# Loading the scan phase's rotation tables in slices, with staged waits on the Vector engine

A Trainium2 kernel in raw Bass, reviewed for correctness before it was run.

## The reference

~~~python
import math
import jax, jax.numpy as jnp
from jax import lax
import numpy as np
D_MODEL = 1024
BATCH = 1
SEQ = 128
DEPTH = 1
DEC_BATCH = 1
DEC_SEQ = 512
PAST_LEN = 128
GRID_W = 64
EPS = 1e-6
D_A = D_MODEL // 4
NH_A = 4
HD_A = D_A // NH_A
CHUNK = 128
D_B = D_MODEL // 2
HD_B = 64
NH_B = D_B // HD_B
NA_WIN_R = 8
NA_WIN_C = 16
ATTN_SCALE = HD_B ** -0.5
D_C = D_MODEL - D_A - D_B
SSM_CH = 16
SSM_G = D_C // SSM_CH
SSM_P = 64
DT_MIN = 0.001
DT_MAX = 0.1
D_IN = 2 * D_A + 3 * D_B + D_C
IN_SPLITS = (2 * D_A, 2 * D_A + D_B, 2 * D_A + 2 * D_B, 2 * D_A + 3 * D_B)
N_EXPERTS = 64
TOP_K = 8
N_EXP_GROUPS = 8
TOPK_GROUPS = 4
D_EXPERT = 256
D_SHARED = 256
ROUTE_SCALE = 2.5
MOE_BLOCK = 128
kernel_name = 'hybrid_prefix_diffusion_step'
def _rmsnorm(x, g):
    x32 = x.astype(jnp.float32)
    y = x32 * lax.rsqrt(jnp.mean(x32 * x32, axis=-1, keepdims=True) + EPS)
    return (y * g.astype(jnp.float32)).astype(x.dtype)
def _chunk_mlp(pa, sgu_g, w_sp, b_sp):
    b_, l_, _ = pa.shape
    z = jax.nn.gelu(pa)
    u, v = z[..., :D_A], z[..., D_A:]
    v32 = v.astype(jnp.float32)
    mu = jnp.mean(v32, axis=-1, keepdims=True)
    var = jnp.mean(jnp.square(v32 - mu), axis=-1, keepdims=True)
    v = ((v32 - mu) * lax.rsqrt(var + EPS) * sgu_g.astype(jnp.float32)).astype(pa.dtype)
    v = v.reshape(b_, l_ // CHUNK, CHUNK, NH_A, HD_A)
    s = jnp.einsum('hij,bnjhd->bnihd', w_sp, v) + b_sp.T[:, :, None]
    return u * s.reshape(b_, l_, D_A)
def _ctx_attn(q, k, v):
    b_, l_ = q.shape[:2]
    qb = q.reshape(b_, l_ // CHUNK, CHUNK, NH_B, HD_B).transpose(1, 0, 2, 3, 4)
    def block(qi):
        s = jnp.einsum('bqhd,bkhd->bhqk', qi, k).astype(jnp.float32) * ATTN_SCALE
        pr = jax.nn.softmax(s, axis=-1).astype(v.dtype)
        return jnp.einsum('bhqk,bkhd->bqhd', pr, v)
    o = lax.map(block, qb)
    return o.transpose(1, 0, 2, 3, 4).reshape(b_, l_, D_B)
def _nat_attn(q, k, v, ck, cv, rpb):
    b_, l_ = q.shape[:2]
    rows = l_ // GRID_W
    wr = min(NA_WIN_R, rows)
    qg = q.reshape(b_, rows, GRID_W, NH_B, HD_B)
    kg = k.reshape(b_, rows, GRID_W, NH_B, HD_B)
    vg = v.reshape(b_, rows, GRID_W, NH_B, HD_B)
    cols = jnp.arange(GRID_W)
    col_start = jnp.clip(cols - NA_WIN_C // 2, 0, GRID_W - NA_WIN_C)
    col_idx = col_start[:, None] + jnp.arange(NA_WIN_C)[None, :]
    col_off = col_idx - cols[:, None] + (NA_WIN_C - 1)
    n_win = wr * NA_WIN_C
    def row_fn(r):
        rs = jnp.clip(r - wr // 2, 0, rows - wr)
        q_r = lax.dynamic_index_in_dim(qg, r, axis=1, keepdims=False)
        k_win = lax.dynamic_slice_in_dim(kg, rs, wr, axis=1)[:, :, col_idx]
        v_win = lax.dynamic_slice_in_dim(vg, rs, wr, axis=1)[:, :, col_idx]
        row_off = rs + jnp.arange(wr) - r + (NA_WIN_R - 1)
        bias = rpb[:, row_off][:, :, col_off].transpose(0, 2, 1, 3)
        s_win = (jnp.einsum('bchd,bwcjhd->bhcwj', q_r, k_win).astype(jnp.float32) * ATTN_SCALE
                 + bias.astype(jnp.float32)[None])
        s_ctx = jnp.einsum('bchd,blhd->bhcl', q_r, ck).astype(jnp.float32) * ATTN_SCALE
        s = jnp.concatenate([s_win.reshape(b_, NH_B, GRID_W, n_win), s_ctx], axis=-1)
        pr = jax.nn.softmax(s, axis=-1).astype(v.dtype)
        p_win = pr[..., :n_win].reshape(b_, NH_B, GRID_W, wr, NA_WIN_C)
        p_ctx = pr[..., n_win:]
        return (jnp.einsum('bhcwj,bwcjhd->bchd', p_win, v_win)
                + jnp.einsum('bhcl,blhd->bchd', p_ctx, cv))
    o = lax.map(row_fn, jnp.arange(rows))
    return o.transpose(1, 0, 2, 3, 4).reshape(b_, l_, D_B)
def _lin_combine(e1, e2):
    a1, b1 = e1
    a2, b2 = e2
    return a1 * a2, a2 * b1 + b2
def _diag_scan(a, bu, h0):
    bu = bu.at[:, 0].add(a * h0)
    a_full = jnp.broadcast_to(a, bu.shape)
    _, h = lax.associative_scan(_lin_combine, (a_full, bu), axis=1)
    return h
def _s5(pc, p, h0):
    b_, l_, _ = pc.shape
    f32 = jnp.float32
    u = pc.astype(f32).reshape(b_, l_, SSM_G, SSM_CH)
    lam = lax.complex(p['ssm_a_re'].astype(f32), p['ssm_a_im'].astype(f32))
    dt = jnp.exp(p['ssm_log_dt'].astype(f32))[..., None]
    lam_bar = jnp.exp(lam * dt)
    b_bar = ((lam_bar - 1) / lam)[..., None] * lax.complex(
        p['ssm_b_re'].astype(f32), p['ssm_b_im'].astype(f32))
    c_mat = lax.complex(p['ssm_c_re'].astype(f32), p['ssm_c_im'].astype(f32))
    if h0 is None:
        h0 = jnp.zeros((b_, 2, SSM_G, SSM_P), jnp.complex64)
    uc = u.astype(jnp.complex64)
    h_f = _diag_scan(lam_bar[0], jnp.einsum('blgc,gpc->blgp', uc, b_bar[0]), h0[:, 0])
    h_b = jnp.flip(_diag_scan(lam_bar[1], jnp.flip(jnp.einsum('blgc,gpc->blgp', uc, b_bar[1]), axis=1),
                              h0[:, 1]), axis=1)
    y = (jnp.real(jnp.einsum('blgp,gcp->blgc', h_f, c_mat[0]))
         + jnp.real(jnp.einsum('blgp,gcp->blgc', h_b, c_mat[1]))
         + p['ssm_d'].astype(f32).reshape(SSM_G, SSM_CH) * u)
    y = jax.nn.gelu(y.reshape(b_, l_, D_C)).astype(pc.dtype)
    out = y * jax.nn.sigmoid(y @ p['w_glu'] + p['b_glu'])
    h_last = jnp.stack([h_f[:, -1], h_b[:, 0]], axis=1)
    return out, h_last
def _moe(h, p):
    b_, l_, d_ = h.shape
    f32 = jnp.float32
    xf = h.reshape(-1, d_)
    t_ = xf.shape[0]
    scores = jax.nn.sigmoid(xf.astype(f32) @ p['w_router'].astype(f32))
    sel = scores + p['b_router'].astype(f32)
    grp = lax.top_k(sel.reshape(t_, N_EXP_GROUPS, N_EXPERTS // N_EXP_GROUPS), 2)[0].sum(-1)
    gidx = lax.top_k(grp, TOPK_GROUPS)[1]
    gmask = jax.nn.one_hot(gidx, N_EXP_GROUPS, dtype=f32).sum(1) > 0
    emask = jnp.repeat(gmask, N_EXPERTS // N_EXP_GROUPS, axis=1)
    _, idx = lax.top_k(jnp.where(emask, sel, -jnp.inf), TOP_K)
    wts = jnp.take_along_axis(scores, idx, axis=1)
    wts = wts / jnp.sum(wts, axis=-1, keepdims=True) * ROUTE_SCALE
    e_flat = idx.reshape(-1)
    tok_flat = jnp.repeat(jnp.arange(t_, dtype=jnp.int32), TOP_K)
    g_flat = wts.reshape(-1)
    order = jnp.argsort(e_flat)
    e_s, tok_s, g_s = e_flat[order], tok_flat[order], g_flat[order]
    counts = jnp.bincount(e_flat, length=N_EXPERTS)
    starts = jnp.cumsum(counts) - counts
    pcounts = (counts + MOE_BLOCK - 1) // MOE_BLOCK * MOE_BLOCK
    pends = jnp.cumsum(pcounts)
    pstarts = pends - pcounts
    dest = pstarts[e_s] + (jnp.arange(t_ * TOP_K) - starts[e_s])
    n_blocks = (t_ * TOP_K + N_EXPERTS * (MOE_BLOCK - 1)) // MOE_BLOCK + 1
    n_pad = n_blocks * MOE_BLOCK
    row_tok = jnp.full((n_pad,), t_, jnp.int32).at[dest].set(tok_s)
    row_gate = jnp.zeros((n_pad,), f32).at[dest].set(g_s)
    blk_exp = jnp.minimum(jnp.searchsorted(pends, jnp.arange(n_blocks) * MOE_BLOCK, side='right'),
                          N_EXPERTS - 1)
    x_pad = jnp.concatenate([xf, jnp.zeros((1, d_), xf.dtype)], axis=0)
    def step(acc, blk):
        toks, gates, e = blk
        xb = x_pad[toks]
        hb = jax.nn.silu(xb @ p['w_e_gate'][e]) * (xb @ p['w_e_up'][e])
        yb = (hb @ p['w_e_down'][e]) * gates[:, None].astype(xb.dtype)
        return acc.at[toks].add(yb), None
    acc, _ = lax.scan(step, jnp.zeros((t_ + 1, d_), xf.dtype),
                      (row_tok.reshape(n_blocks, MOE_BLOCK), row_gate.reshape(n_blocks, MOE_BLOCK), blk_exp))
    shared = (jax.nn.silu(xf @ p['w_s_gate']) * (xf @ p['w_s_up'])) @ p['w_s_down']
    return (acc[:t_] + shared).reshape(b_, l_, d_)
def _layer(x, mod, p, ctx):
    sh1, sc1, g1, sh2, sc2, g2 = jnp.split(mod, 6, axis=-1)
    b_, l_, _ = x.shape
    h = _rmsnorm(x, p['g_pre_mix']) * (1 + sc1) + sh1
    pa, pq, pk, pv, pc = jnp.split(h @ p['w_in'], IN_SPLITS, axis=-1)
    q = pq.reshape(b_, l_, NH_B, HD_B)
    k = pk.reshape(b_, l_, NH_B, HD_B)
    v = pv.reshape(b_, l_, NH_B, HD_B)
    ya = _chunk_mlp(pa, p['sgu_g'], p['w_sp'], p['b_sp'])
    if ctx is None:
        yb = _ctx_attn(q, k, v)
        yc, h_last = _s5(pc, p, None)
        state = (k, v, jnp.real(h_last), jnp.imag(h_last))
    else:
        ck, cv, s_re, s_im = ctx
        yb = _nat_attn(q, k, v, ck, cv, p['rpb'])
        yc, _ = _s5(pc, p, lax.complex(s_re.astype(jnp.float32), s_im.astype(jnp.float32)))
        state = None
    mixed = jnp.concatenate([ya, yb, yc], axis=-1) @ p['w_out']
    x = x + g1 * _rmsnorm(mixed, p['g_post_mix'])
    h = _rmsnorm(x, p['g_pre_ffn']) * (1 + sc2) + sh2
    x = x + g2 * _rmsnorm(_moe(h, p), p['g_post_ffn'])
    return x, state
def setup_inputs(seed: int = 0) -> dict:
    key = jax.random.key(seed)
    ks = iter(jax.random.split(key, 48))
    f32 = jnp.float32
    def nrm(shape, scale):
        return jax.random.normal(next(ks), shape, f32) * scale
    L = DEPTH
    return {
        'x_prompt': nrm((BATCH, SEQ, D_MODEL), 1.0),
        'x_sample': nrm((DEC_BATCH, DEC_SEQ, D_MODEL), 1.0),
        'cache_k': nrm((DEC_BATCH, DEPTH, PAST_LEN, NH_B, HD_B), 1.0),
        'cache_v': nrm((DEC_BATCH, DEPTH, PAST_LEN, NH_B, HD_B), 1.0),
        'state_ssm_re': nrm((DEC_BATCH, DEPTH, 2, SSM_G, SSM_P), 0.1),
        'state_ssm_im': nrm((DEC_BATCH, DEPTH, 2, SSM_G, SSM_P), 0.1),
        'c': nrm((DEC_BATCH, D_MODEL), 1.0),
        'c_ctx': nrm((D_MODEL,), 1.0),
        'g_pre_mix': 1.0 + nrm((L, D_MODEL), 0.02),
        'g_post_mix': 1.0 + nrm((L, D_MODEL), 0.02),
        'g_pre_ffn': 1.0 + nrm((L, D_MODEL), 0.02),
        'g_post_ffn': 1.0 + nrm((L, D_MODEL), 0.02),
        'w_ada': nrm((L, D_MODEL, 6 * D_MODEL), 0.5 * D_MODEL ** -0.5),
        'b_ada': nrm((L, 6 * D_MODEL), 0.02),
        'w_in': nrm((L, D_MODEL, D_IN), D_MODEL ** -0.5),
        'w_out': nrm((L, D_A + D_B + D_C, D_MODEL), (D_A + D_B + D_C) ** -0.5),
        'sgu_g': 1.0 + nrm((L, D_A), 0.02),
        'w_sp': nrm((L, NH_A, CHUNK, CHUNK), CHUNK ** -0.5),
        'b_sp': 1.0 + nrm((L, NH_A, CHUNK), 0.02),
        'rpb': nrm((L, NH_B, 2 * NA_WIN_R - 1, 2 * NA_WIN_C - 1), 0.1),
        'ssm_a_re': -0.5 + nrm((L, 2, SSM_G, SSM_P), 0.01),
        'ssm_a_im': math.pi * jnp.arange(SSM_P, dtype=f32) + nrm((L, 2, SSM_G, SSM_P), 0.01),
        'ssm_log_dt': jax.random.uniform(next(ks), (L, 2, SSM_G), f32, math.log(DT_MIN), math.log(DT_MAX)),
        'ssm_b_re': nrm((L, 2, SSM_G, SSM_P, SSM_CH), (2 * SSM_CH) ** -0.5),
        'ssm_b_im': nrm((L, 2, SSM_G, SSM_P, SSM_CH), (2 * SSM_CH) ** -0.5),
        'ssm_c_re': nrm((L, 2, SSM_G, SSM_CH, SSM_P), SSM_P ** -0.5),
        'ssm_c_im': nrm((L, 2, SSM_G, SSM_CH, SSM_P), SSM_P ** -0.5),
        'ssm_d': nrm((L, D_C), 1.0),
        'w_glu': nrm((L, D_C, D_C), D_C ** -0.5),
        'b_glu': nrm((L, D_C), 0.02),
        'w_router': nrm((L, D_MODEL, N_EXPERTS), D_MODEL ** -0.5),
        'b_router': nrm((L, N_EXPERTS), 0.01),
        'w_e_gate': nrm((L, N_EXPERTS, D_MODEL, D_EXPERT), D_MODEL ** -0.5),
        'w_e_up': nrm((L, N_EXPERTS, D_MODEL, D_EXPERT), D_MODEL ** -0.5),
        'w_e_down': nrm((L, N_EXPERTS, D_EXPERT, D_MODEL), D_EXPERT ** -0.5),
        'w_s_gate': nrm((L, D_MODEL, D_SHARED), D_MODEL ** -0.5),
        'w_s_up': nrm((L, D_MODEL, D_SHARED), D_MODEL ** -0.5),
        'w_s_down': nrm((L, D_SHARED, D_MODEL), D_SHARED ** -0.5),
    }
def reference(x_prompt, x_sample, cache_k, cache_v, state_ssm_re, state_ssm_im, c, c_ctx,
              g_pre_mix, g_post_mix, g_pre_ffn, g_post_ffn, w_ada, b_ada, w_in, w_out,
              sgu_g, w_sp, b_sp, rpb, ssm_a_re, ssm_a_im, ssm_log_dt, ssm_b_re, ssm_b_im,
              ssm_c_re, ssm_c_im, ssm_d, w_glu, b_glu, w_router, b_router,
              w_e_gate, w_e_up, w_e_down, w_s_gate, w_s_up, w_s_down):
    xp = x_prompt
    xs = x_sample
    new_k, new_v, new_re, new_im = [], [], [], []
    for l in range(DEPTH):
        p = {
            'g_pre_mix': g_pre_mix[l], 'g_post_mix': g_post_mix[l],
            'g_pre_ffn': g_pre_ffn[l], 'g_post_ffn': g_post_ffn[l],
            'w_in': w_in[l], 'w_out': w_out[l],
            'sgu_g': sgu_g[l], 'w_sp': w_sp[l], 'b_sp': b_sp[l], 'rpb': rpb[l],
            'ssm_a_re': ssm_a_re[l], 'ssm_a_im': ssm_a_im[l], 'ssm_log_dt': ssm_log_dt[l],
            'ssm_b_re': ssm_b_re[l], 'ssm_b_im': ssm_b_im[l],
            'ssm_c_re': ssm_c_re[l], 'ssm_c_im': ssm_c_im[l], 'ssm_d': ssm_d[l],
            'w_glu': w_glu[l], 'b_glu': b_glu[l],
            'w_router': w_router[l], 'b_router': b_router[l],
            'w_e_gate': w_e_gate[l], 'w_e_up': w_e_up[l], 'w_e_down': w_e_down[l],
            'w_s_gate': w_s_gate[l], 'w_s_up': w_s_up[l], 'w_s_down': w_s_down[l],
        }
        mod_ctx = (jax.nn.silu(c_ctx) @ w_ada[l] + b_ada[l])[None, None, :]
        mod_lat = (jax.nn.silu(c) @ w_ada[l] + b_ada[l])[:, None, :]
        xp, (k_l, v_l, s_re_l, s_im_l) = _layer(xp, mod_ctx, p, None)
        xs, _ = _layer(xs, mod_lat, p, (cache_k[:, l], cache_v[:, l], state_ssm_re[:, l], state_ssm_im[:, l]))
        new_k.append(k_l)
        new_v.append(v_l)
        new_re.append(s_re_l)
        new_im.append(s_im_l)
    return (xp, xs, jnp.stack(new_k, axis=1), jnp.stack(new_v, axis=1),
            jnp.stack(new_re, axis=1), jnp.stack(new_im, axis=1))
_drawn_inputs = setup_inputs
def setup_inputs(seed=0):
    import zlib
    import numpy as np
    out = dict(_drawn_inputs(seed))
    spreads = {}
    factors = {'state_ssm_re': 3.247,
     'state_ssm_im': 3.384,
     'g_pre_mix': 3.064,
     'g_post_mix': 3.498,
     'g_post_ffn': 26.595,
     'sgu_g': 3.042,
     'b_sp': 4.659,
     'rpb': 5.41,
     'ssm_a_re': 21.441,
     'b_glu': 5.482,
     'cache_k': 8.0,
     'cache_v': 8.0}
    for name, (base, spread) in spreads.items():
        noise = np.random.default_rng([zlib.crc32(name.encode()), seed]).standard_normal(out[name].shape)
        drawn = base * np.exp(spread * noise) if base else spread * noise
        out[name] = __import__('jax').numpy.asarray(drawn.astype(out[name].dtype))
    for name, factor in factors.items():
        out[name] = (out[name] * factor).astype(out[name].dtype)
    return out
~~~

## The kernel before

This version passed the check below.

Parts that the change does not touch are left out, as marked.

~~~python
from contextlib import ExitStack
import numpy as np
import concourse.bass as bass
from concourse import mybir
F32 = mybir.dt.float32
BF16 = mybir.dt.bfloat16
I32 = mybir.dt.int32
ALU = mybir.AluOpType
ACT = mybir.ActivationFunctionType
AX = mybir.AxisListType
P = 128
D = 1024
KD = D // P
LAT, CTX = 512, 128
TOK = LAT + CTX
NT = TOK // P
CTX_T = NT - 1
D_A, D_B, D_C = 256, 512, 256
D_IN = 2 * D_A + 3 * D_B + D_C
NH_A = 4
NH, HD = 8, 64
GW, GR = 64, 8
WIN = 16
QC = P // GR
KC = 32
KC0 = [0, 8, 24, 32]
KEYS = GR * KC
KIND = [0, 1, 1, 2]
SHIFT = 16
BW = SHIFT + KC
G, NS, CH = 16, 64, 16
GD = 2 * G
Q = 8
CL, CC = LAT // Q, CTX // Q
NC = CL + CC
SL = CL + 1 + CC + 1
NR = SL - 1
NE, TOPK, NG, TOPG = 64, 8, 8, 4
F = 256
EPS = 1e-6
ROUTE_SCALE = 2.5
U = 4
SB = 64
MAXB = TOK // SB
MAXR = 96
RING = [0, 1, 3, 2]
MAT_RING = [3, 1, 2]
NEXT_BITS = 10
NEXT = 1 << NEXT_BITS
PINNED = 1 << 14
OFF = 32768
NEG = -1e30
TAKEN = -2e30
MASKED = -30000.0
TWO_PI = 2 * np.pi
PI_HI = 6.28125
PI_MID = 0.00193500518798828125
PI_LO = float(TWO_PI - PI_HI - PI_MID)
ROUND = 1.5 * 2.0 ** 23
# ... lines 60 to 71 left out
def project(nc, k, a):
# ... lines 73 to 76 left out
    X = k.mixed_flat.rearrange("p (t n) -> p t n", t=NT)
# ... lines 78 to 103 left out
    BA, BB = sb("BA", [P, GD, CH]), sb("BB", [P, GD, CH])
# ... lines 105 to 111 left out
    A, B = k.ring[3], k.mixed_flat[:, 0:GD * P]
# ... lines 113 to 151 left out
    jobs += [("v", t) for t in range(NT)] + [("pc", t) for t in range(NT)]
    at = {job: n for n, job in enumerate(jobs)}
    NB = 3
    last_of = {("in", 0): ("pa", NT - 1), ("in", 1): ("q", (3, 1)), ("in", 2): ("k", (3, 1)),
# ... lines 156 to 163 left out
    def _(sp):
        for v, c in enumerate((a["c_ctx"].rearrange("(p k) -> p k", k=KD), a["c"][0].rearrange("(p k) -> p k", k=KD))):
            sp.dma_start(cT[:, v, :], c).then_inc(c_in, 16)
        def load(*what):
# ... lines 168 to 183 left out
        def s5_load(dst, src):
            nonlocal n_in
            n_in += 1
            sp.dma_start(dst, src).then_inc(s5_in, 16)
        for i, prm in enumerate((a["ssm_a_re"], a["ssm_a_im"])):
            for h in range(2):
                s5_load(aa[:, i, h * NS:(h + 1) * NS], prm[0].rearrange("d g p -> (d g) p"))
        s5_load(h0s[:, 0:NS], a["state_ssm_re"][0, 0].rearrange("d g p -> (d g) p"))
        s5_load(h0s[:, NS:P], a["state_ssm_im"][0, 0].rearrange("d g p -> (d g) p"))
        s5_load(ldt[:, :], a["ssm_log_dt"][0].rearrange("d g -> (d g)").partition_broadcast(P))
        for tile, pair in ((bre_im, (a["ssm_b_re"], a["ssm_b_im"])), (bim_re, (a["ssm_b_im"], a["ssm_b_re"]))):
            for h, prm in enumerate(pair):
                s5_load(tile[:, h * NS * CH:(h + 1) * NS * CH], prm[0].rearrange("d g p c -> (d g) (p c)"))
        for i, (top, low) in enumerate(((a["ssm_c_re"], a["ssm_c_im"]), (a["ssm_c_im"], a["ssm_c_re"]))):
            for h, prm in enumerate((top, low)):
                s5_load(cc[i][:, :, h * NS:(h + 1) * NS], prm[0].rearrange("d (e g) c p -> (g c) (d e) p", e=2))
        s5_load(dB[:, :], a["ssm_d"][0].partition_broadcast(CH))
# ... lines 201 to 234 left out
        sp.wait_ge(rot_ready, 1)
        sp.dma_start(k.rotD[0], A[:, 0:GD * SL]).then_inc(rot_out, 16)
        sp.dma_start(k.rotD[1], B[:, 0:GD * SL]).then_inc(rot_out, 16)
        sp.wait_ge(acc_ready, at[("ada", 11)] + 1)
        sp.wait_ge(v_sent[0], 48)
# ... lines 240 to 250 left out
    def _(pool):
# ... lines 252 to 280 left out
        def fetch(c):
            part = slice(512 * c, 512 * c + 512)
            pool.dma_start(brow[:, c % 2, :], a["b_ada"][0][part].partition_broadcast(2)).then_inc(row_in[c % 2], 16)
            if c // 2 in group_gain:
                half = slice((c % 2) * 512, (c % 2) * 512 + 512)
                pool.dma_start(grow[:, c % 2, :], group_gain[c // 2][0][half].partition_broadcast(2)).then_inc(row_in[c % 2], 16)
        sent = [0, 0]
# ... lines 288 to 307 left out
    def _(act):
# ... lines 309 to 328 left out
        act.activation(rms[:, :], ss[:, :], ACT.Sqrt, bias=k.eps[:, :], scale=1.0 / D).then_inc(rms_done, 1)
        for n, (kind, i) in enumerate(jobs):
            src = bank[n % NB]
            if (kind, i) == ("pa", 3):
# ... lines 333 to 360 left out
            elif kind in "qk":
                j, part = i
                dst = k.qT if kind == "q" else k.kT
                tok = slice(0, LAT) if part == 0 else slice(LAT, TOK)
                dst, src = dst[:, j, tok], src[:, 0:(LAT, CTX)[part]]
                if kind == "q" and part == 0:
# ... lines 367 to 391 left out
    def _(dve):
# ... lines 393 to 404 left out
        dve.wait_ge(acc_taken, at[("xT", (NT - 1, 1))] + 1)
        for vec, tok in ((1, slice(0, LAT)), (0, slice(LAT, TOK))):
            for kk in range(KD):
                ts(hT[:, kk, tok], hT[:, kk, tok], modT[:, 1, kk, vec:vec + 1], modT[:, 0, kk, vec:vec + 1],
# ... lines 409 to 431 left out
        dve.wait_ge(c_t, 1)
        for i, dst in enumerate((C1, C2)):
            src = bank[6 - i][:, 0:4 * P] if i == 0 else bank[4][:, 0:4 * P]
            src = src.rearrange("p (g c) -> p g c", c=CH)
# ... lines 436 to 489 left out
        def matrix(powers_r, powers_i, m1, m2, op):
            for d in range(2):
                g = slice(d * G, (d + 1) * G)
                w = slice(d * G * P, (d + 1) * G * P)
                va, vb = (z.rearrange("p (g s c) -> p s g c", g=G, c=CH) for z in (A[:, w], B[:, w]))
                shape = [P, Q, G, CH]
# ... lines 496 to 520 left out
        dve.wait_ge(mat_out, 48)
        cosT, sinT = (z[:, 0:GD * SL].rearrange("p (g i) -> p g i", i=SL) for z in (A, B))
        spare = [z[:, GD * SL:GD * (SL + CL // 2)] for z in (A, B)]
        dve.memset(cosT[:, :, 0:1], 1.0)
        v(dve.memset(sinT[:, :, 0:1], 0.0))
        n = 1
        while n <= CL:
# ... lines 528 to 530 left out
            t0_, t1_ = (x[:, 0:GD * m].rearrange("p (g i) -> p g i", i=m) for x in spare)
            c_lo, s_lo, c_hi, s_hi = cosT[:, :, 0:m], sinT[:, :, 0:m], cosT[:, :, n:n + m], sinT[:, :, n:n + m]
            tt(t0_, c_lo, br, ALU.mult)
            v(tt(t1_, s_lo, bi, ALU.mult))
# ... lines 535 to 540 left out
            n *= 2
        cp(cosT[:, :, CL + 1:SL], cosT[:, :, 0:CC + 1])
        cp(sinT[:, :, CL + 1:SL], sinT[:, :, 0:CC + 1]).then_inc(rot_ready, 1)
        gate = slice(D_A, 2 * D_A)
        dve.wait_ge(acc_taken, at[("pa", NT - 1)] + 1)
        for t in range(NT):
# ... lines 547 to 585 left out
    def _(pe):
# ... lines 587 to 607 left out
        def turned_sum(c):
            pe.wait_ge(acc_taken, at[("ada", c)] + 1)
            g, lane = c // 2, slice(64 * (c % 2), 64 * (c % 2) + 64)
            for kk in range(KD):
                col = (g * KD + kk) * 2
# ... lines 613 to 635 left out
        for t in range(NT):
            if t == 2:
# ... lines 638 to 647 left out
                last.then_inc(b_t, 1)
                for i, out in enumerate((bank[6], bank[4])):
                    for q in range(4):
                        last = pe.transpose(out[:, q * P:(q + 1) * P], cc[i][:, q, :], ident[:, :])
# ... lines 652 to 676 left out
        def s5_kernels(g0):
            if g0 == 0:
                pe.wait_ge(XT_taken, GD // 4)
            for g in range(g0, g0 + G // 4):
                col = slice(g * CH, (g + 1) * CH)
                pe.matmul(bank[5][:, col], lhsT=A[:, g * P:(g + 1) * P], rhs=C1[:, g, :], start=True, stop=True)
                b = G + g
# ... lines 684 to 765 left out
def attend(nc, k, a):
# ... lines 767 to 770 left out
    NKEY = KEYS + P
# ... lines 772 to 784 left out
    NU = len(units)
    lanes = [slice(0, HD), slice(HD, P)]
    block = scope.enter_context(nc.Block())
    def keys(u):
# ... lines 789 to 804 left out
    def _(pool):
        for hp in range(NH // 2):
            if hp >= 2:
                pool.wait_ge(bias_used, 4 * (hp - 1))
            for x in range(2):
                rows = skew[:, 2 * hp + x, :].rearrange("p (r j) -> p r j", j=BW)
                for kind, off in enumerate((SHIFT, SHIFT - QC // 2, SHIFT - QC)):
                    ins = pool.tensor_tensor(bias[hp % 2][:, x, kind, :].rearrange("p (r j) -> p r j", j=KC),
                                             rows[:, :, off:off + KC],
# ... lines 814 to 818 left out
            act.wait_ge(max_ready, u + 1)
            if u >= 2:
                act.wait_ge(t_ready, u - 1)
            for x in range(2):
                last = act.activation(prob[u % 2][:, x, 0:keys(u)], both(u)[:, x, :], ACT.Exp, bias=nmax[:, u % 2, x:x + 1],
                                      accum_out=psum_[:, u % 2, x:x + 1])
            last.then_inc(exp_ready, 1)
        def transposed(u):
            act.wait_ge(t_ready, u + 1)
            if u >= 2:
                act.wait_ge(o_ready, u - 1)
            act.activation(pT[u % 2][:, :, 0:keys(u)], psum[:, 4:6, 0:keys(u)], ACT.Copy).then_inc(pT_ready, 1)
        def out(u):
            hp, t = units[u]
            act.wait_ge(o_ready, u + 1)
            dst = k.mixedT[:, 2 + hp, :]
            dst = dst[:, LAT:TOK] if t is None else query_columns(dst[:, 0:LAT], t)
            src = bank[6 + u % 2][:, 0:P]
            act.activation(dst, src if t is None else src.rearrange("p (r c) -> p r c", c=QC), ACT.Copy).then_inc(o_taken, 1)
        def gated(n):
            act.wait_ge(ya_t, n + 1)
            if n < 2:
                act.activation(k.mixedT[:, n, 0:LAT], bank[n], ACT.Copy).then_inc(ya_taken, 1)
            else:
                act.activation(k.mixedT[:, 0:2, LAT:TOK], bank[0][:, 0:2 * P].rearrange("p (c n) -> p c n", c=2),
                               ACT.Copy).then_inc(ya_taken, 1)
        exps(0)
        for u in range(NU):
            if u + 1 < NU:
                exps(u + 1)
            if u == NU - 1:
                gated(0)
                gated(1)
            if u >= 2:
                out(u - 2)
            transposed(u)
        out(NU - 2)
        gated(2)
        out(NU - 1)
    @block.vector
    def _(dve):
        v = k.dve_chain.on(dve)
        tt, cp = dve.tensor_tensor, dve.tensor_copy
        def top(u):
            hp, t = units[u]
            dve.wait_ge(s_ready, u + 1)
            s = both(u)
            if t is not None:
                dve.wait_ge(bias_ready, hp + 1)
                tt(s[:, :, 0:KEYS], s[:, :, 0:KEYS], bias[hp % 2][:, :, KIND[t], :], ALU.add).then_inc(bias_used, 1)
                dve.wait_ge(bias_used, 4 * hp + t + 1)
            dve.tensor_reduce(nmax[:, u % 2, :], s, axis=AX.X, op=ALU.max, negate=True).then_inc(max_ready, 1)
        def norm(u):
            dve.wait_ge(exp_ready, u + 1)
            v(dve.reciprocal(pinv[:, u % 2, :], psum_[:, u % 2, :]))
            p = prob[u % 2][:, :, 0:keys(u)]
            tt(p, p, pinv[:, u % 2, :].unsqueeze(2).to_broadcast([P, 2, keys(u)]), ALU.mult).then_inc(prob_ready, 1)
        top(0)
        top(1)
        for u in range(NU):
            norm(u)
            if u + 2 < NU:
                top(u + 2)
    @block.tensor
    def _(pe):
        def scores(u):
            hp, t = units[u]
            if u >= 2:
                pe.wait_ge(exp_ready, u - 1)
            s = both(u)
            spans = [(0, P)] if t is None else [(0, KEYS), (KEYS, NKEY)]
            for n, (lo, hi) in enumerate(spans):
                for x, lane in enumerate(lanes):
                    q, kk = k.qT[lane, hp, :], k.kT[lane, hp, :]
                    if t is None:
                        q, kk = q[:, LAT:TOK], kk[:, LAT:TOK]
                    else:
                        q = q[:, t * P:(t + 1) * P]
                        kk = ckT[lane, hp, :] if n else \
                            kk[:, 0:LAT].rearrange("p (r c) -> p r c", c=GW)[:, :, KC0[t]:KC0[t] + KC]
                    last = pe.matmul(s[:, x, lo:hi], lhsT=q, rhs=kk, start=True, stop=True)
            last.then_inc(s_ready, 1)
        def turn(u):
            pe.wait_ge(prob_ready, u + 1)
            if u >= 1:
                pe.wait_ge(pT_ready, u)
            for x in range(2):
                for n in range(keys(u) // P):
                    last = pe.transpose(bank[4 + x][:, n * P:(n + 1) * P], prob[u % 2][:, x, n * P:(n + 1) * P], ident[:, :])
            last.then_inc(t_ready, 1)
        def values(u):
            hp, t = units[u]
            pe.wait_ge(pT_ready, u + 1)
            if u >= 2:
                pe.wait_ge(o_taken, u - 1)
            if t == 0 and hp == 0:
                pe.wait_ge(v_in, 16 * 16)
            vals = [k.vctx] if t is None else [Vw[:, t, 0, :], Vw[:, t, 1, :], cvs]
            for n, val in enumerate(vals):
                for x, lane in enumerate(lanes):
                    last = pe.matmul(bank[6 + u % 2][lane, 0:P], lhsT=val[:, (2 * hp + x) * HD:(2 * hp + x + 1) * HD],
                                     rhs=pT[u % 2][:, x, n * P:(n + 1) * P], start=(n == 0), stop=(n == len(vals) - 1))
            last.then_inc(o_ready, 1)
        def gated(n):
            if n < 2:
                for t in range(4):
                    last = pe.transpose(bank[n][:, t * P:(t + 1) * P], k.z[:, t, n * P:(n + 1) * P], ident[:, :])
            else:
                for c in range(2):
                    last = pe.transpose(bank[0][:, c * P:(c + 1) * P], k.z[:, CTX_T, c * P:(c + 1) * P], ident[:, :])
            last.then_inc(ya_t, 1)
        scores(0)
        scores(1)
        for u in range(NU):
            if u + 2 < NU:
                scores(u + 2)
            if u == NU - 1:
                gated(0)
                gated(1)
            turn(u)
            if u >= 1:
                values(u - 1)
        pe.wait_ge(ya_taken, 1)
        gated(2)
        values(NU - 1)
    scope.close()
    k.clear_sems()
def scan(nc, k, a):
    bank, ident, ring = k.bank, k.ident, k.ring
    scope = ExitStack()
    sem = k.scoped_sem(scope)
    sb = k.scoped(scope)
    XT, Wc, Ws = (ring[i][:, :] for i in MAT_RING)
    near = k.near
    cosT, sinT, decay = sb("cosT", [P, GD, SL]), sb("sinT", [P, GD, SL]), sb("decay", [P, GD, SL])
    Uf, Ub = sb("Uf", [P, G, SL]), sb("Ub", [P, G, SL])
    vin, turned, H = ([sb(f"{n}{i}", [P, 4, SL]) for i in range(2)] for n in ("vin", "turned", "H"))
    cH, sH = ([sb(f"{n}{i}", [P, G, SL]) for i in range(2)] for n in ("cH", "sH"))
    yb = sb("yb", [P, G * P])
    y2 = sb("y2", [P, Q, D_C])
    yT, sg = k.hT[:, 0:2, :], k.hT[:, 2, :]
    wg = sb("wg", [P, 2, D_C])
    bg = sb("bg", [P, 2])
    fin = sb("fin", [G, 2, P])
    st = sb("st", [G, 2, 2, NS])
    mats_in, near_in = k.mats_in, k.near_in
    rot_in, glu_in = sem("rot_in"), sem("glu_in")
    u_zero, u_t, u_taken = sem("u_zero"), sem("u_t"), sem("u_taken")
    V_ready, V_taken, vin_ready, H_ready, cs_ready = sem("V_ready"), sem("V_taken"), sem("vin_ready"), sem("H_ready"), sem("cs_ready2")
    Y_ready, Y_taken = sem("Y_ready"), sem("Y_taken")
    fin_t, st_ready, st_out = sem("fin_t"), sem("st_ready"), sem("st_out")
    yT_t, yT_taken, z_ready, sg_ready, sg_used = sem("yT_t"), sem("yT_taken"), sem("z_ready"), sem("sg_ready"), sem("sg_used")
    block = scope.enter_context(nc.Block())
    DIRS = (1, 0)
    NM = 8
    def groups(m):
        d, n = DIRS[m // 4], m % 4
        return slice(d * G + 4 * n, d * G + 4 * n + 4)
    @block.sync
    def _(sp):
        sp.dma_start(cosT[:, :, :], k.rotD[0].rearrange("p (g i) -> p g i", i=SL)).then_inc(rot_in, 16)
        sp.dma_start(sinT[:, :, :], k.rotD[1].rearrange("p (g i) -> p g i", i=SL)).then_inc(rot_in, 16)
        sp.dma_start(wg[:, :, :], a["w_glu"][0].rearrange("(i p) n -> p i n", p=P)).then_inc(glu_in, 16)
        sp.dma_start(bg[:, :], a["b_glu"][0].rearrange("(o p) -> p o", p=P), allow_slow_non_contiguous=True).then_inc(glu_in, 16)
        w_out = a["w_out"][0].rearrange("(k p) n -> p k n", p=P)
        sp.dma_start(ring[0][:, :].rearrange("p (k n) -> p k n", k=KD), w_out[:, :, 0:512]).then_inc(k.wout_in[0], 16)
        sp.wait_ge(V_ready, NM)
        sp.dma_start(ring[3][:, :].rearrange("p (k n) -> p k n", k=KD), w_out[:, :, 512:1024]).then_inc(k.wout_in[1], 16)
        for n, d in enumerate(DIRS):
            sp.wait_ge(st_ready, n + 1)
            for part, dst in enumerate((k.outs["new_re"], k.outs["new_im"])):
                sp.dma_start(dst[0, 0, d], st[:, d, part, :]).then_inc(st_out, 16)
        sp.wait_ge(st_out, 64)
    @block.gpsimd
    def _(pool):
        for z in (Uf, Ub):
            pool.memset(z[:, :, 0:1], 0.0)
            last = pool.memset(z[:, :, CL + 1:CL + 2], 0.0)
        last.then_inc(u_zero, 1)
    GB = 6
    halves = [(z, g0, min(GB, G - g0)) for z in (1, 0) for g0 in range(0, G, GB)]
    @block.scalar
    def _(act):
        act.wait_ge(u_zero, 1)
        for n, (z, g0, m) in enumerate(halves):
            act.wait_ge(u_t, n + 1)
            src = bank[6 + n % 2][:, 0:m * NC].rearrange("p (g c) -> p g c", c=NC)
            dst = (Uf, Ub)[z]
            act.activation(dst[:, g0:g0 + m, 1:CL + 1], src[:, :, 0:CL], ACT.Copy)
            act.activation(dst[:, g0:g0 + m, CL + 2:SL], src[:, :, CL:NC], ACT.Copy).then_inc(u_taken, 1)
        def turned_back(n):
            act.wait_ge(yT_t, n + 1)
            h, t4 = n // 2, 4 * (n % 2)
            src = bank[n % 2][:, 0:4 * NR].rearrange("p (t r) -> p t r", r=NR)
            dst = yT[:, h, :].rearrange("p (r t) -> p t r", t=Q)[:, t4:t4 + 4, :]
            act.activation(dst[:, :, 0:CL], src[:, :, 0:CL], ACT.Copy)
            act.activation(dst[:, :, CL:NC], src[:, :, CL + 1:NR], ACT.Copy).then_inc(yT_taken, 1)
        for m in range(NM):
            n = m % 4
            act.wait_ge(Y_ready, m + 1)
            if m < 4:
                act.activation(yb[0:NR, n * 512:(n + 1) * 512], bank[4 + m % 2][0:NR, :], ACT.Copy).then_inc(Y_taken, 1)
            else:
                act.activation(y2[0:NR, :, n * 4 * CH:(n + 1) * 4 * CH].rearrange("p t (g c) -> p g t c", g=4),
                               bank[4 + m % 2][0:NR, :].rearrange("p (g t c) -> p g t c", g=4, c=CH),
                               ACT.Gelu_apprx_tanh).then_inc(Y_taken, 1)
            if m == 6:
                turned_back(0)
                turned_back(1)
        turned_back(2)
        turned_back(3)
        act.wait_ge(glu_in, 32)
        for o in range(2):
            act.wait_ge(z_ready, o + 1)
            if o:
                act.wait_ge(sg_used, 1)
            act.activation(sg[:, 0:LAT], bank[2 + 4 * o][:, :], ACT.Sigmoid, bias=bg[:, o:o + 1])
            act.activation(sg[:, LAT:TOK], bank[3 + 4 * o][:, 0:CTX], ACT.Sigmoid, bias=bg[:, o:o + 1]).then_inc(sg_ready, 1)
    @block.vector
    def _(dve):
        v = k.dve_chain.on(dve)
        tt, cp = dve.tensor_tensor, dve.tensor_copy
        dve.memset(decay[:, :, 0:1], 0.0)
        v(dve.memset(decay[:, :, CL + 1:CL + 2], 0.0))
        for lo, n in ((1, CL), (CL + 2, CC)):
            cp(decay[:, :, lo:lo + n], k.decay8[:, :].unsqueeze(2).to_broadcast([P, GD, n]))
        dve.wait_ge(rot_in, 32)
        def end_states(i):
            d = DIRS[i]
            dve.wait_ge(fin_t, i + 1)
            v(cp(fin[:, :, :], bank[6][0:G, 0:2 * P].rearrange("p (x n) -> p x n", x=2)))
            tt(st[:, d, 0, :], fin[:, 0, 0:NS], fin[:, 1, NS:P], ALU.subtract)
            tt(st[:, d, 1, :], fin[:, 0, NS:P], fin[:, 1, 0:NS], ALU.add).then_inc(st_ready, 1)
        for m in range(NM):
            i, n, gd, b = m // 4, m % 4, groups(m), 2 * (m % 2)
            dve.wait_ge(V_ready, m + 1)
            V, W = (bank[b + j][:, 0:4 * SL].rearrange("p (g i) -> p g i", i=SL) for j in range(2))
            out, other, h = vin[m % 2], turned[m % 2], H[m % 2]
            tt(out[:, :, :], V, cosT[:, gd, :], ALU.mult)
            tt(other[:, :, :], W, sinT[:, gd, :], ALU.mult).then_inc(V_taken, 1)
            dve.wait_ge(V_taken, m + 1)
            tt(out[0:NS], out[0:NS], other[0:NS], ALU.add)
            tt(out[NS:P], out[NS:P], other[NS:P], ALU.subtract).then_inc(vin_ready, 1)
            dve.wait_ge(vin_ready, 2 * m + 1)
            cp(out[:, :, 0], k.h0[:, gd]).then_inc(vin_ready, 1)
            dve.wait_ge(vin_ready, 2 * m + 2)
            dve.tensor_tensor_scan(h[:, :, :].rearrange("p g i -> p (g i)"),
                                   decay[:, gd, :].rearrange("p g i -> p (g i)"),
                                   out[:, :, :].rearrange("p g i -> p (g i)"), 0.0, ALU.mult, ALU.add).then_inc(H_ready, 1)
            dve.wait_ge(H_ready, m + 1)
            tt(cH[i][:, 4 * n:4 * n + 4, :], h[:, :, :], cosT[:, gd, :], ALU.mult)
            tt(sH[i][:, 4 * n:4 * n + 4, :], h[:, :, :], sinT[:, gd, :], ALU.mult).then_inc(cs_ready, 1)
            if m == 5:
                end_states(0)
        end_states(1)
        for o in range(2):
            dve.wait_ge(sg_ready, o + 1)
            tt(k.mixedT[:, 6 + o, :], yT[:, o, :], sg[:, :], ALU.mult).then_inc(sg_used, 1)
    @block.tensor
    def _(pe):
        def channels(n):
            z, g0, m = halves[n]
            if n >= 2:
                pe.wait_ge(u_taken, n - 1)
            for g in range(m):
                chan = k.pc[0:NC, g0 + g, :, :].rearrange("p s c -> p (s c)")
                out = bank[6 + n % 2][:, g * NC:(g + 1) * NC]
                if z == 0:
                    last = pe.transpose(out, chan, ident[0:NC, 0:NC])
                else:
                    last = pe.matmul(out, lhsT=chan, rhs=k.flip80[0:NC, :], start=True, stop=True)
            last.then_inc(u_t, 1)
        def inputs(m):
            i, n = m // 4, m % 4
            d, b = DIRS[i], 2 * (m % 2)
            src = (Uf, Ub)[d]
            pe.wait_ge(u_taken, 3 * i + (4 * n + 3) // GB + 1)
            if m >= 2:
                pe.wait_ge(V_taken, m - 1)
            for g in range(4):
                gd, u = d * G + 4 * n + g, src[:, 4 * n + g, :]
                col = slice(g * SL, (g + 1) * SL)
                pe.matmul(bank[b][:, col], lhsT=XT[:, gd * P:(gd + 1) * P], rhs=u, start=True, stop=True)
                pe.matmul(bank[b + 1][0:NS, col], lhsT=XT[:, gd * P + NS:(gd + 1) * P], rhs=u, start=True, stop=True)
                last = pe.matmul(bank[b + 1][NS:P, col], lhsT=XT[:, gd * P:gd * P + NS], rhs=u, start=True, stop=True)
            last.then_inc(V_ready, 1)
        def outputs(m):
            i, n = m // 4, m % 4
            d, out = DIRS[i], bank[4 + m % 2]
            if m >= 2:
                pe.wait_ge(Y_taken, m - 1)
            if i:
                pe.wait_ge(Y_taken, n + 1)
                pe.matmul(out[0:NR, :], lhsT=k.flip[0:NR, 0:NR], rhs=yb[0:NR, n * 512:(n + 1) * 512],
                          start=True, stop=False)
                for g in range(4):
                    gg = 4 * n + g
                    pe.matmul(out[0:NR, g * P:(g + 1) * P], lhsT=Uf[:, gg, 1:SL], rhs=near[:, gg, :], start=False, stop=False)
            pe.wait_ge(cs_ready, m + 1)
            for g in range(4):
                gg = 4 * n + g
                gd, o = d * G + gg, out[0:NR, g * P:(g + 1) * P]
                w = slice(gd * P, (gd + 1) * P)
                pe.matmul(o, lhsT=cH[i][:, gg, 0:NR], rhs=Wc[:, w], start=(i == 0), stop=False)
                last = pe.matmul(o, lhsT=sH[i][:, gg, 0:NR], rhs=Ws[:, w], start=False, stop=(i == 0 or g == 3))
            last.then_inc(Y_ready, 1)
        def end_states(i):
            if i:
                pe.wait_ge(st_ready, 1)
            for j, z in enumerate((cH[i], sH[i])):
                last = pe.transpose(bank[6][0:G, j * P:(j + 1) * P], z[:, :, SL - 1], ident[:, :])
            last.then_inc(fin_t, 1)
        def turn_back(n):
            h, t4 = n // 2, 4 * (n % 2)
            if n >= 2:
                pe.wait_ge(yT_taken, n - 1)
            for t in range(4):
                last = pe.transpose(bank[n % 2][:, t * NR:(t + 1) * NR], y2[0:NR, t4 + t, h * P:(h + 1) * P],
                                    ident[0:NR, 0:NR])
            last.then_inc(yT_t, 1)
        pe.wait_ge(k.pc_in, 16 * Q)
        for n in range(3):
            channels(n)
        pe.wait_ge(mats_in, 48)
        inputs(0)
        inputs(1)
        for n in range(3, 6):
            channels(n)
        pe.wait_ge(u_taken, 6)
        inputs(2)
        outputs(0)
        inputs(3)
        outputs(1)
        inputs(4)
        outputs(2)
        inputs(5)
        outputs(3)
        end_states(0)
        inputs(6)
        pe.wait_ge(near_in, 16 * Q)
        outputs(4)
        inputs(7)
        outputs(5)
        outputs(6)
        pe.wait_ge(V_taken, NM)
        pe.wait_ge(Y_taken, 6)
        turn_back(0)
        turn_back(1)
        outputs(7)
        end_states(1)
        pe.wait_ge(Y_taken, NM)
        turn_back(2)
        turn_back(3)
        pe.wait_ge(glu_in, 32)
        for o in range(2):
            for i in range(2):
                pe.wait_ge(yT_taken, 2 * i + 2)
                for j, (lo, n) in enumerate(((0, LAT), (LAT, CTX))):
                    if o == 1 and i == 0 and j == 0:
                        pe.wait_ge(st_ready, 2)
                    last = pe.matmul(bank[2 + 4 * o + j][:, 0:n], lhsT=wg[:, i, o * P:(o + 1) * P], rhs=yT[:, i, lo:lo + n],
                                     start=(i == 0), stop=(i == 1))
            last.then_inc(z_ready, 1)
    scope.close()
    k.clear_sems()
def route(nc, k, a, scope, block):
    sem, bank, ident, ring, hT = k.sem, k.bank, k.ident, k.ring, k.hT
    sb = k.scoped(scope)
    gate_b, scale_b = k.gates
    shift_b = sb("shift2_b", [P, D])
    lat_rows = (gate_b[:, :], shift_b[:, :], scale_b[:, :])
    ctx_rows = (k.dn[3][:, 0:D], k.dn[3][:, D:2 * D], k.dn[0][:, 0:D])
    tmp = sb("tmp", [P, D])
    h2 = [sb(f"h2_{i}", [P, D]) for i in range(2)]
    ss, ssum, rms, rstd = (sb(n, [P, NT, 2]) for n in ("ss2", "ssum2", "rms2", "rstd2"))
    ss2 = sb("ss3", [P, NT])
    wr = sb("w_rt", [P, KD, NE])
    br = sb("b_rt", [P, NE])
    scores, sel, wts = (sb(n, [P, NT, NE]) for n in ("scores", "sel2", "wts"))
    w = NT * NE
    m8 = shift_b[:, 0:w].rearrange("p (n m) -> p n m", m=8)
    cmp1, cmp2 = (scale_b[:, i * w:(i + 1) * w].rearrange("p (t g h) -> p t g h", t=NT, g=NG) for i in range(2))
    msel, rep_ = (z[:, 2 * w:3 * w].rearrange("p (t e) -> p t e", e=NE) for z in (scale_b, gate_b))
    grp, low = sb("grp", [P, NT, NG]), sb("low", [P, NG, NG])
    rank = sb("rank", [P, NT, NG])
    gmask = sb("gmask", [P, NT * NG], I32)
    top8 = sb("top8", [P, NT, 8])
    fresh = shift_b[:, 512:512 + w].rearrange("p (t e) -> p t e", e=NE)
    wsum, winv = sb("wsum", [P, NT]), sb("winv", [P, NT])
    selb = sb("selb", [P, NT, NE], BF16)
    tri = sb("tri", [P, P], BF16)
    ones = sb("ones", [P, P], BF16)
    pos = sb("pos", [P, NT, NE])
    lane, lane_next, lane64 = sb("lane", [P, 1]), sb("lane_next", [P, 1]), sb("lane64", [P, 1])
    key, key_add = sb("key", [NE, NE + 1]), sb("key_add", [NE, NE + 1])
    above, visits = gate_b[0:NE, 6 * NE:7 * NE], gate_b[0:NE, 8 * NE:9 * NE + 1]
    rank_e, rank_s = sb("rank_e", [NE, 1]), sb("rank_s", [NE, NE])
    sort, visits_b, expert_b = sb("sort", [NE, NE], BF16), sb("visits_b", [NE, P], BF16), sb("expert_b", [NE, P], BF16)
    sorted_ = gate_b[:, 0:2 * NE].rearrange("p (x s) -> p x s", x=2)
# ... lines 1218 to 1239 left out
    def _(sp):
        for tile, g in ((gate_b, 2), (shift_b, 3), (scale_b, 4)):
            sp.dma_start(tile[:, :], k.modD[1, g].partition_broadcast(P)).then_inc(b_in, 16)
        for t in range(NT):
            sp.dma_start(k.x1[:, t, :], x_src[t]).then_inc(x_in, 16)
        for tile, g in zip(ctx_rows, (2, 3, 4)):
            sp.dma_start(tile, k.modD[0, g].partition_broadcast(P)).then_inc(ctx_b, 16)
        sp.dma_start(wr[:, :, :], a["w_router"][0].rearrange("(p k) e -> p k e", k=KD)).then_inc(wr_in, 16)
        sp.dma_start(br[:, :], a["b_router"][0].partition_broadcast(P)).then_inc(wr_in, 16)
# ... lines 1249 to 1339 left out
    def _(dve):
# ... lines 1341 to 1344 left out
        for t in range(NT):
# ... lines 1346 to 1353 left out
            for h in range(2):
                half = slice(h * 512, (h + 1) * 512)
                last = stt(tmp[:, half], bank[2 * (t % 2) + h][:, :], rstd[:, t, 0:1], gate_r[:, half], ALU.mult, ALU.mult)
            v(last)
# ... lines 1358 to 1556 left out
def load_gu(sp, k, a, e, u):
    for h, w in enumerate((a["w_e_gate"][0], a["w_e_up"][0])):
        dst = k.ring[RING[u]][:, h * KD * F:(h + 1) * KD * F]
        if isinstance(e, int):
# ... lines 1561 to 1571 left out
def experts(nc, k, a, scope, block):
# ... lines 1573 to 1584 left out
    FH = F // 2
# ... lines 1586 to 1597 left out
    def look(eng, field, it, u, top):
        at = slice(u * P + it, u * P + it + 1) if isinstance(it, int) else bass.ds(it + u * P, 1)
        return eng.value_load(k.table[0:1, field, at], min_val=0, max_val=top)
    def ahead(it, u, n):
# ... lines 1602 to 1615 left out
    def _(sp):
# ... lines 1617 to 1638 left out
        next_down(middle, U - 1)
        for i, vec in enumerate((1, 0)):
            sp.dma_start(k.gates[i][:, :], k.modD[vec, 5].partition_broadcast(P)).then_inc(k.gate_in, 16)
        for u in range(U):
# ... lines 1643 to 1817 left out
def combine(nc, k, a):
# ... lines 1819 to 1823 left out
    W = TOPK * D
    stage = [rings[:, 0:W], rings[:, W:2 * W], k.downs[:, :, :].rearrange("p u n -> p (u n)")]
    NS_ = len(stage)
    DV = 384
    DP = D - DV
# ... lines 1829 to 1843 left out
    def _(sp):
        for t in range(NT):
            if t >= NS_:
                sp.wait_ge(summed, t - NS_ + 1)
                sp.wait_ge(right_ready, t - NS_ + 1)
            for j, (lo, hi) in enumerate(pieces[t]):
                cols = slice(lo * D, hi * D)
                sp.dma_start(stage[t % NS_][:, cols], rows[t * P:(t + 1) * P, cols]).then_inc(parts_in[t][j], 16)
        for t in range(NT):
# ... lines 1853 to 1856 left out
    def _(pe):
        for t in range(NT):
# ... lines 1859 to 1862 left out
            for b, lo, hi in spans:
                pe.matmul(bank[b][:, 0:hi - lo], lhsT=ident[:, :], rhs=k.accs[:, t, lo:hi], start=True, stop=False)
            for piece, (first, end) in enumerate(pieces[t]):
                pe.wait_ge(parts_in[t][piece], 16)
                for j in range(first, end):
# ... lines 1868 to 1921 left out
NAMES = ["x_prompt", "x_sample", "cache_k", "cache_v", "state_ssm_re", "state_ssm_im", "c", "c_ctx",
# ... lines 1923 to 1926 left out
OUTS = [("y_p", (1, CTX, D)), ("y_s", (1, LAT, D)), ("new_k", (1, 1, CTX, NH, HD)), ("new_v", (1, 1, CTX, NH, HD)),
        ("new_re", (1, 1, 2, G, NS)), ("new_im", (1, 1, 2, G, NS))]
def build(nc, ins, outs):
    ctx = ExitStack()
    with ctx:
        def sem(name):
            return ctx.enter_context(nc.semaphore(name))
        def scoped(stack):
            def sb(name, shape, dt=F32):
                return stack.enter_context(nc.sbuf_tensor(name, shape, dt))
            return sb
        def dram(name, shape):
            return nc.dram_tensor(name, shape, F32, kind="Internal").ap()
# ... lines 1940 to 1943 left out
        def scoped_sem(stack):
            def new(name):
                s = stack.enter_context(nc.semaphore(name))
# ... lines 1947 to 1958 left out
        k.psum = ctx.enter_context(nc.psum_tensor("banks", [P, 8, 512], F32))
# ... lines 1960 to 1964 left out
        k.matD = dram("matD", [3, P, GD * P])
        k.rotD = dram("rotD", [2, P, GD * SL])
        k.skewD = dram("skewD", [QC, NH, 15, BW])
        k.h2D = dram("h2D", [2 * TOK, 512])
# ... lines 1969 to 2023 left out
def kernel(**inputs):
# ... lines 2025 to 2028 left out
    ins = {n: nc.dram_tensor(n, x.shape, mybir.dt.from_np(x.dtype), kind="ExternalInput").ap() for n, x in arrays.items()}
    outs = {n: nc.dram_tensor(n, shape, F32, kind="ExternalOutput").ap() for n, shape in OUTS}
# ... lines 2031 to 2034 left out
~~~

## The change

The scan phase used to load all of `cosT` and `sinT` before its first rotation could start. This version fetches the tables in three slices, in the order in which the trips use them: four groups for trip 0, the other twelve of the backward direction for trips 1 to 3, then the sixteen forward groups. The Vector engine waits for the first slice before the loop and for the later slices at trips 1 and 4, so the rotation work overlaps the rest of the load.

~~~diff
--- before.py
+++ after.py
@@ -975,10 +975,11 @@
         d, n = DIRS[m // 4], m % 4
         return slice(d * G + 4 * n, d * G + 4 * n + 4)
     @block.sync
     def _(sp):
-        sp.dma_start(cosT[:, :, :], k.rotD[0].rearrange("p (g i) -> p g i", i=SL)).then_inc(rot_in, 16)
-        sp.dma_start(sinT[:, :, :], k.rotD[1].rearrange("p (g i) -> p g i", i=SL)).then_inc(rot_in, 16)
+        for g in (slice(G, G + 4), slice(G + 4, GD), slice(0, G)):
+            for rot, tile in enumerate((cosT, sinT)):
+                sp.dma_start(tile[:, g, :], k.rotD[rot].rearrange("p (g i) -> p g i", i=SL)[:, g, :]).then_inc(rot_in, 16)
         sp.dma_start(wg[:, :, :], a["w_glu"][0].rearrange("(i p) n -> p i n", p=P)).then_inc(glu_in, 16)
         sp.dma_start(bg[:, :], a["b_glu"][0].rearrange("(o p) -> p o", p=P), allow_slow_non_contiguous=True).then_inc(glu_in, 16)
         w_out = a["w_out"][0].rearrange("(k p) n -> p k n", p=P)
         sp.dma_start(ring[0][:, :].rearrange("p (k n) -> p k n", k=KD), w_out[:, :, 0:512]).then_inc(k.wout_in[0], 16)
@@ -1053,8 +1054,10 @@
             i, n, gd, b = m // 4, m % 4, groups(m), 2 * (m % 2)
             dve.wait_ge(V_ready, m + 1)
             V, W = (bank[b + j][:, 0:4 * SL].rearrange("p (g i) -> p g i", i=SL) for j in range(2))
             out, other, h = vin[m % 2], turned[m % 2], H[m % 2]
+            if m in (1, 4):
+                dve.wait_ge(rot_in, 32 * (2 if m == 1 else 3))
             tt(out[:, :, :], V, cosT[:, gd, :], ALU.mult)
             tt(other[:, :, :], W, sinT[:, gd, :], ALU.mult).then_inc(V_taken, 1)
             dve.wait_ge(V_taken, m + 1)
             tt(out[0:NS], out[0:NS], other[0:NS], ALU.add)
~~~

## The check

The check is the build for the chip, then a run in the instruction-level simulator with its race detector on. The run must end, and the outputs must be finite and agree with the reference within bounds. The ways it can end:

A. it passes
B. a data race: two accesses to the same memory (SBUF, PSUM or DRAM) that nothing orders, a PSUM bank conflict among them
C. a semaphore race: a wait that different increments can meet, or an increment or clear that is not ordered with a wait and can change what the wait sees
D. deadlock or hang: instructions wait on each other for ever, whether the build finds the cycle, the simulator stops, or the run times out
E. NaN or inf turns up in an output or on the way
F. wrong values: finite, but they differ from the reference by more than the check allows
G. a read of memory that was never written or still holds another tile's data, or an access out of bounds
H. the build refuses the kernel: no space, an operand or instruction that the hardware rules do not allow, or a check of the builder such as low-precision accumulation
I. the chip stops the program with an error

## The review, before the run

**Slices against use.** `DIRS = (1, 0)` and `groups(m)` give trip 0 groups 16–19, trips 1–3 groups 20–31 and trips 4–7 groups 0–15. The three slices are `slice(G, G + 4)`, `slice(G + 4, GD)` and `slice(0, G)`, which is 16–20, 20–32 and 0–16. They cover all 32 groups once, in the order of use.

**Shapes and layout.** SL = 64 + 1 + 16 + 1 = 82. Source and destination are both `[128, n, 82]` fp32 views, with n = 4, 12 and 16, and the partition stays in dim 0. Nothing is out of bounds and no cast is needed.

**Totals.** Six DMAs of 16 give 96. The waits are 32 before the loop, 64 at `m == 1` and 96 at `m == 4`. Every threshold is reached, so there is no hang. The last wait collects every increment before the scope closes and the semaphores are cleared.

**Other users of the tables.** `cosT` and `sinT` are read only by the Vector engine: the two input products, and the later `cH` and `sH` products of the same trip. These follow the waits in program order. `decay` does not depend on them.

**PSUM and the PE.** The new waits stand after `V_ready` and before the reads of V and W. They only delay `V_taken`, and `inputs(m)` still waits for that. SP issues all six loads before its own `sp.wait_ge(V_ready, NM)`, so no cycle appears.

**What the counts prove.** This place deserves the least trust. All six DMAs are issued by `sp` with nothing between them, and all use `.then_inc(rot_in, 16)`. The Vector engine's first wait, `dve.wait_ge(rot_in, 32)`, is meant to say that the cos and sin pieces of slice 0 have landed. While it waits, 96 increments can be outstanding on that semaphore.

The Trainium skill's page "DMA: Bandwidth & Descriptors" says that a DMA's 16 is a sum of separate increments from up to 16 SDMA engines. It adds that completion is not FIFO across DMAs of one issuer, and that two DMAs in flight on one semaphore can fill each other's count.

With 128 partitions in the outer dim, each of the six DMAs uses 16 engines. Suppose eight engines run through all six pieces while the other eight have finished none. The count is then 8 × 6 = 48, so the wait for 32 passes while half of slice 0 has not arrived.

The wait for 64 has the same fault. Eleven engines that finish all six give 66 while five engines still owe data of slice 1. Only the 96 is sound, because it is the full total.

Before the change, 32 was also the full total of two DMAs, so only one set of increments could meet it. `V_ready` does not help, since it orders the PE and not these loads.

The surrounding code keeps partial waits apart: `k.wout_in[0]` and `k.wout_in[1]`, `parts_in[t][j]` for each piece, and `b_in` beside `ctx_b`. The other DMA waits visible in this phase, such as `glu_in` 32 and `near_in` `16 * Q`, look like full totals.

A race detector should therefore report a wait on `rot_in` that different increments can satisfy. If it looked only at memory, the same hole would be a data race: a DMA write of `cosT` against the `tensor_tensor` read. If the simulator completes one queue's DMAs in order and the detector trusts that, the run passes with right numbers.

The repair is one semaphore per slice, each waited for at 32.

**Numerics.** The arithmetic is unchanged.

Chances: A 10%, B 6%, C 80%, D 1%, E 0.5%, F 1%, G 1%, H 0.5%, I 0%.

Forecast: C

## The result

The version failed with a semaphore race.

~~~text
SemaphoreRace: DVE (I-2614) waits for semaphore $194 rot_in >= 32, which can be met by SP (I-2525) (incremented it to 16), SP (I-2526) (incremented it to 32) and also by SP (I-2529) (incremented it to 80), SP (I-2530) (incremented it to 96): on hardware the wait may pass after either.
~~~

## The repair

A later version passed the same check. Against the failing version:

~~~diff
--- before.py
+++ after.py
@@ -956,35 +956,35 @@
     cH, sH = ([sb(f"{n}{i}", [P, G, SL]) for i in range(2)] for n in ("cH", "sH"))
     yb = sb("yb", [P, G * P])
     y2 = sb("y2", [P, Q, D_C])
     yT, sg = k.hT[:, 0:2, :], k.hT[:, 2, :]
     wg = sb("wg", [P, 2, D_C])
     bg = sb("bg", [P, 2])
     fin = sb("fin", [G, 2, P])
     st = sb("st", [G, 2, 2, NS])
     mats_in, near_in = k.mats_in, k.near_in
-    rot_in, glu_in = sem("rot_in"), sem("glu_in")
+    rot_in, glu_in = [sem(f"rot_in{i}") for i in range(3)], sem("glu_in")
     u_zero, u_t, u_taken = sem("u_zero"), sem("u_t"), sem("u_taken")
     V_ready, V_taken, vin_ready, H_ready, cs_ready = sem("V_ready"), sem("V_taken"), sem("vin_ready"), sem("H_ready"), sem("cs_ready2")
     Y_ready, Y_taken = sem("Y_ready"), sem("Y_taken")
     fin_t, st_ready, st_out = sem("fin_t"), sem("st_ready"), sem("st_out")
     yT_t, yT_taken, z_ready, sg_ready, sg_used = sem("yT_t"), sem("yT_taken"), sem("z_ready"), sem("sg_ready"), sem("sg_used")
     block = scope.enter_context(nc.Block())
     DIRS = (1, 0)
     NM = 8
     def groups(m):
         d, n = DIRS[m // 4], m % 4
         return slice(d * G + 4 * n, d * G + 4 * n + 4)
     @block.sync
     def _(sp):
-        for g in (slice(G, G + 4), slice(G + 4, GD), slice(0, G)):
+        for part, g in enumerate((slice(G, G + 4), slice(G + 4, GD), slice(0, G))):
             for rot, tile in enumerate((cosT, sinT)):
-                sp.dma_start(tile[:, g, :], k.rotD[rot].rearrange("p (g i) -> p g i", i=SL)[:, g, :]).then_inc(rot_in, 16)
+                sp.dma_start(tile[:, g, :], k.rotD[rot].rearrange("p (g i) -> p g i", i=SL)[:, g, :]).then_inc(rot_in[part], 16)
         sp.dma_start(wg[:, :, :], a["w_glu"][0].rearrange("(i p) n -> p i n", p=P)).then_inc(glu_in, 16)
         sp.dma_start(bg[:, :], a["b_glu"][0].rearrange("(o p) -> p o", p=P), allow_slow_non_contiguous=True).then_inc(glu_in, 16)
         w_out = a["w_out"][0].rearrange("(k p) n -> p k n", p=P)
         sp.dma_start(ring[0][:, :].rearrange("p (k n) -> p k n", k=KD), w_out[:, :, 0:512]).then_inc(k.wout_in[0], 16)
         sp.wait_ge(V_ready, NM)
         sp.dma_start(ring[3][:, :].rearrange("p (k n) -> p k n", k=KD), w_out[:, :, 512:1024]).then_inc(k.wout_in[1], 16)
         for n, d in enumerate(DIRS):
             sp.wait_ge(st_ready, n + 1)
             for part, dst in enumerate((k.outs["new_re"], k.outs["new_im"])):
@@ -1037,32 +1037,32 @@
             act.activation(sg[:, LAT:TOK], bank[3 + 4 * o][:, 0:CTX], ACT.Sigmoid, bias=bg[:, o:o + 1]).then_inc(sg_ready, 1)
     @block.vector
     def _(dve):
         v = k.dve_chain.on(dve)
         tt, cp = dve.tensor_tensor, dve.tensor_copy
         dve.memset(decay[:, :, 0:1], 0.0)
         v(dve.memset(decay[:, :, CL + 1:CL + 2], 0.0))
         for lo, n in ((1, CL), (CL + 2, CC)):
             cp(decay[:, :, lo:lo + n], k.decay8[:, :].unsqueeze(2).to_broadcast([P, GD, n]))
-        dve.wait_ge(rot_in, 32)
+        dve.wait_ge(rot_in[0], 32)
         def end_states(i):
             d = DIRS[i]
             dve.wait_ge(fin_t, i + 1)
             v(cp(fin[:, :, :], bank[6][0:G, 0:2 * P].rearrange("p (x n) -> p x n", x=2)))
             tt(st[:, d, 0, :], fin[:, 0, 0:NS], fin[:, 1, NS:P], ALU.subtract)
             tt(st[:, d, 1, :], fin[:, 0, NS:P], fin[:, 1, 0:NS], ALU.add).then_inc(st_ready, 1)
         for m in range(NM):
             i, n, gd, b = m // 4, m % 4, groups(m), 2 * (m % 2)
             dve.wait_ge(V_ready, m + 1)
             V, W = (bank[b + j][:, 0:4 * SL].rearrange("p (g i) -> p g i", i=SL) for j in range(2))
             out, other, h = vin[m % 2], turned[m % 2], H[m % 2]
             if m in (1, 4):
-                dve.wait_ge(rot_in, 32 * (2 if m == 1 else 3))
+                dve.wait_ge(rot_in[1 if m == 1 else 2], 32)
             tt(out[:, :, :], V, cosT[:, gd, :], ALU.mult)
             tt(other[:, :, :], W, sinT[:, gd, :], ALU.mult).then_inc(V_taken, 1)
             dve.wait_ge(V_taken, m + 1)
             tt(out[0:NS], out[0:NS], other[0:NS], ALU.add)
             tt(out[NS:P], out[NS:P], other[NS:P], ALU.subtract).then_inc(vin_ready, 1)
             dve.wait_ge(vin_ready, 2 * m + 1)
             cp(out[:, :, 0], k.h0[:, gd]).then_inc(vin_ready, 1)
             dve.wait_ge(vin_ready, 2 * m + 2)
             dve.tensor_tensor_scan(h[:, :, :].rearrange("p g i -> p (g i)"),
~~~

## Why

**The lines.** The change issues six DMAs from `sp` with nothing between them. Each carries `.then_inc(rot_in, 16)` on one semaphore. The Vector engine then waits at running totals: `dve.wait_ge(rot_in, 32)` before the loop, and `dve.wait_ge(rot_in, 32 * (2 if m == 1 else 3))` at trips 1 and 4, which is 64 and 96.

A running total below the full sum does not name particular transfers unless something orders the increments of one transfer after those of another, and nothing in the code does that.

**The message.** Slices come in the outer loop and cos, sin in the inner one. The six DMAs, counted in issue order, bring the total to 16, 32 (slice 0), 48, 64 (slice 1), 80, 96 (slice 2). The message gives I-2525 and I-2526 as 16 and 32, and I-2529 and I-2530 as 80 and 96. The numbers I-2525 to I-2530 are consecutive, so these are the slice 0 pair and the slice 2 pair.

The waiter I-2614 asks for 32. Only the wait before the loop asks for that, so I-2614 is that wait.

Two complete DMAs are enough to reach 32. The slice 2 pair alone adds 32, and the tool counts that pair as another way to meet the wait. Partial completions of several transfers can also add up to 32, as in the review's example, while part of groups 16–19 is still missing.

Trip 0 reads just those groups next, in `tt(out[:, :, :], V, cosT[:, gd, :], ALU.mult)` and the `sinT` product. `V_ready` does not close the hole, because it orders the PE and not these loads.

**The other two waits.** The wait for 64 has the same weakness by the same arithmetic: any four of the six DMAs meet it. The wait for 96 is sound, because it needs every increment. The message names the wait for 32 alone, so the tool neither confirms nor denies this for the 64.

**Why the earlier version passed.** Two DMAs gave 32 in all and the wait asked for 32. One complete set of increments, and no smaller one, could meet it.

**The repair.** Three lines or groups of lines carry it:

- `rot_in, glu_in = [sem(f"rot_in{i}") for i in range(3)], sem("glu_in")` makes a semaphore per slice.
- `.then_inc(rot_in[part], 16)` sends each slice's two increments to its own semaphore. `enumerate` only supplies the index.
- `dve.wait_ge(rot_in[0], 32)` and `dve.wait_ge(rot_in[1 if m == 1 else 2], 32)` each ask for the full total of one semaphore.

No transfer of another slice can now raise the count that a wait looks at. The two DMAs of a slice still share a semaphore. That is safe, because the wait needs all 32.

Trips 2–3 and 5–7 follow the waits of trips 1 and 4 in the Vector engine's program order. This is a cure and not a silencing: the waits now state what the reads need. The slicing, the order of issue and the trips at which the engine waits are unchanged, so the intended overlap remains.

**Not settled.** The message does not say why I-2527 and I-2528 are missing from its list. No run shows wrong values or how much time the slicing saves.

## On a chip

Yes, it could do harm: the wait can pass before all of slice 0 has landed, and the Vector engine could then multiply by stale bytes in `cosT` or `sinT` and give wrong results with no error. This rests on the Trainium skill's page "DMA: Bandwidth & Descriptors", which says that a later DMA's early engine completions can fill the count of an earlier one on the same semaphore, and reports stale partitions on trn2 when two DMAs in flight shared one semaphore. By that page each engine's increment lands only after that engine's earlier writes, so with all six DMAs on the same 16 engines the danger is some engines running ahead of others, not the whole slice 2 pair landing first. How often it would happen with these six transfers is not shown.

## The review in hindsight

The review forecast C and the tool named the same semaphore and the same wait. The deciding step was to set each threshold against all increments that may be outstanding: "While it waits, 96 increments can be outstanding on that semaphore." Its remark that before the change "32 was also the full total of two DMAs" explains why the same line `dve.wait_ge(rot_in, 32)` was sound in one version and not in the next. The proposed repair, one semaphore per slice waited for at 32, is the one that later passed.

The worked example split the DMAs by engine to reach 48. The tool lists a simpler way to 32, the slice 2 pair, but the split by engine is the way that fits the page's account of a chip when all six DMAs use the same 16 engines. The claim that the wait for 64 is equally unsound follows from the arithmetic but is not confirmed by the message, which names only the wait for 32.

## What to carry to other kernels

When one load is cut into pieces so that compute can start early, compare every wait with the highest count that its semaphore can reach while the wait stands. A wait below that count does not by itself say which pieces have landed, even when one engine issues them in order. Give each piece that is waited for separately its own semaphore and wait for its full total. An old wait line that the change leaves alone needs checking too, because its threshold may have stopped being the full total.
